# A change to a kernel

A Trainium2 kernel in Tile. Each change is traced through the code before it is run; then its result is given, and at the end why.

## The inputs

From the reference program:

~~~python
D_MODEL = 1024
BATCH = 1
SEQ = 1024
DEPTH = 2
DEC_BATCH = 8
DEC_SEQ = 1
PAST_LEN = 1024
PAGE_SIZE = 128
N_MIXERS = 2
N_A = (DEPTH + 1) // 2
N_B = DEPTH // 2
D_RNN = D_MODEL
LRU_BLOCKS = 4
LRU_BW = D_RNN // LRU_BLOCKS
LRU_C = 8.0
CONV_W = 4
N_HEADS = 16
N_KV = 4
GROUP = N_HEADS // N_KV
HEAD_DIM = 64
Q_DIM = N_HEADS * HEAD_DIM
KV_DIM = N_KV * HEAD_DIM
QKV_DIM = Q_DIM + 2 * KV_DIM
WINDOW = 128
BLOCK = WINDOW
D_FF = 4 * D_MODEL
RMS_EPS = 1e-6
NEG_INF = -1e30
kernel_name = "hybrid_rglru_swa_sink_decoder_step"
_drawn_inputs = setup_inputs
def setup_inputs(seed: int = 0) -> dict:
    key = jax.random.key(seed)
    ks = jax.random.split(key, 24)
    f32 = jnp.float32
    w_buf = min(WINDOW, PAST_LEN)
    def nrm(k, shape, scale):
        return jax.random.normal(k, shape, f32) * scale
    u = jax.random.uniform(ks[15], (N_A, D_RNN), f32, minval=0.9, maxval=0.999)
    a_base = u ** (1.0 / LRU_C)
    lam = jnp.log(a_base) - jnp.log1p(-a_base)
    return {
        "x_prompt": nrm(ks[0], (BATCH, SEQ, D_MODEL), 1.0),
        "x_sample": nrm(ks[1], (DEC_BATCH, DEC_SEQ, D_MODEL), 1.0),
        "state_rglru_h": nrm(ks[2], (N_A, DEC_BATCH, D_RNN), 0.5),
        "state_rglru_conv": nrm(ks[3], (N_A, DEC_BATCH, CONV_W - 1, D_RNN), 1.0),
        "cache_swa_k": nrm(ks[4], (N_B, DEC_BATCH, w_buf, N_KV, HEAD_DIM), 1.0),
        "cache_swa_v": nrm(ks[5], (N_B, DEC_BATCH, w_buf, N_KV, HEAD_DIM), 1.0),
        "norm_mix_g": 1.0 + nrm(ks[6], (DEPTH, D_MODEL), 0.02),
        "norm_mlp_g": 1.0 + nrm(ks[7], (DEPTH, D_MODEL), 0.02),
        "lru_w_in": nrm(ks[8], (N_A, D_MODEL, 2 * D_RNN), D_MODEL ** -0.5),
        "lru_conv_w": nrm(ks[9], (N_A, CONV_W, D_RNN), CONV_W ** -0.5),
        "lru_conv_b": nrm(ks[10], (N_A, D_RNN), 0.01),
        "lru_w_a": nrm(ks[11], (N_A, LRU_BLOCKS, LRU_BW, LRU_BW), LRU_BW ** -0.5),
        "lru_b_a": nrm(ks[12], (N_A, D_RNN), 0.01),
        "lru_w_x": nrm(ks[13], (N_A, LRU_BLOCKS, LRU_BW, LRU_BW), LRU_BW ** -0.5),
        "lru_b_x": nrm(ks[14], (N_A, D_RNN), 0.01),
        "lru_lambda": lam,
        "lru_w_out": nrm(ks[16], (N_A, D_RNN, D_MODEL), D_RNN ** -0.5),
        "attn_w_qkv": nrm(ks[17], (N_B, D_MODEL, QKV_DIM), D_MODEL ** -0.5),
        "attn_q_norm": 1.0 + nrm(ks[18], (N_B, HEAD_DIM), 0.02),
        "attn_k_norm": 1.0 + nrm(ks[19], (N_B, HEAD_DIM), 0.02),
        "attn_sinks": nrm(ks[20], (N_B, N_HEADS), 0.5),
        "attn_w_out": nrm(ks[21], (N_B, Q_DIM, D_MODEL), Q_DIM ** -0.5),
        "mlp_w_up": nrm(ks[22], (DEPTH, D_MODEL, D_FF), D_MODEL ** -0.5),
        "mlp_w_down": nrm(ks[23], (DEPTH, D_FF, D_MODEL), 0.7 * D_FF ** -0.5),
    }
def setup_inputs(seed=0):
    import zlib
    import numpy as np
    out = dict(_drawn_inputs(seed))
    spreads = {}
    factors = {'norm_mlp_g': 2.911,
     'lru_b_a': 25.613,
     'lru_b_x': 8.0,
     'attn_q_norm': 45.392,
     'attn_k_norm': 7.856,
     'attn_sinks': 200.0}
    for name, (base, spread) in spreads.items():
        noise = np.random.default_rng([zlib.crc32(name.encode()), seed]).standard_normal(out[name].shape)
        drawn = base * np.exp(spread * noise) if base else spread * noise
        out[name] = __import__('jax').numpy.asarray(drawn.astype(out[name].dtype))
    for name, factor in factors.items():
        out[name] = (out[name] * factor).astype(out[name].dtype)
    return out
~~~

## The kernel

This version passes the check below. Parts that the changes do not touch are left out, as marked.

~~~python
import math
from contextlib import ExitStack
import numpy as np
import concourse.bass as bass
import concourse.tile as tile
from concourse import mybir
from concourse._compat import with_exitstack
F32 = mybir.dt.float32
F32R = mybir.dt.float32r
AF = mybir.ActivationFunctionType
ALU = mybir.AluOpType
PSUM = bass.MemoryType.PSUM
P = 128
# ... lines 14 to 17 left out
T = SEQ + NS
CH = T // 3
NCH = 3
DFF = 4096
NB = SEQ // P
# ... lines 23 to 29 left out
QT = T // 4
KCOLS = [slice(c * CH, (c + 1) * CH) for c in range(NCH)]
QCOLS = [slice(0, 3 * P), slice(3 * P, 6 * P), slice(6 * P, T)]
# ... lines 33 to 37 left out
VEC = {}
# ... lines 39 to 53 left out
def trunk(ctx: ExitStack, tc: tile.TileContext, I, O):
    nc = tc.nc
    pe, act, dve, pool, sp = nc.tensor, nc.scalar, nc.vector, nc.gpsimd, nc.sync
    cp = ctx.enter_context(tc.tile_pool(name="cp", bufs=1))
    ap = ctx.enter_context(tc.tile_pool(name="ap", bufs=33))
    wp = ctx.enter_context(tc.tile_pool(name="wp", bufs=12))
    rp = ctx.enter_context(tc.tile_pool(name="rp", bufs=2))
    small = {}
    open_small = ctx.enter_context(ExitStack())
    psum = {}
    open_banks = ctx.enter_context(ExitStack())
    rs = {}
    def swap_banks(name):
        open_banks.close()
        psum["pool"] = open_banks.enter_context(tc.tile_pool(name=name, bufs=8, space=PSUM, reuse_waits="tile"))
    swap_banks("p0")
    def swap_small(name, bufs, width=CH):
# ... lines 71 to 73 left out
        small["pool"] = open_small.enter_context(tc.tile_pool(name=name, bufs=bufs, reuse_waits="tile"))
# ... lines 75 to 81 left out
    def W(s="w"):
        return wp.tile([P, T], F32, tag="W", name=nm(s))
    def S(s="s", n=CH):
        t = small["pool"].tile([P, small["width"]], F32, tag="S", name=nm(s))
        return t if n == small["width"] else t[:, :n]
    BANKS = {"N": 1, "P": 3, "S": 2, "T": 1, "O": 1}
    ring = ["P", "P", "P", "S", "S", "T", "O"]
    turn = [0]
    def B(tag=None):
        if tag is None:
            tag = ring[turn[0] % len(ring)]
            turn[0] += 1
        return psum["pool"].tile([P, 512], F32, tag=tag, bufs=BANKS[tag], name=nm("b" + tag))
# ... lines 95 to 100 left out
    def r_(x):
        return x.bitcast(F32R)
    def cs(c):
        return c if isinstance(c, slice) else slice(c * CH, (c + 1) * CH)
# ... lines 105 to 113 left out
    def V(n, m=0):
        o, _ = VEC[n]
# ... lines 116 to 121 left out
    def fetch(n):
        while len(raws) < min(n, len(units)):
            name, j, src, _ = units[len(raws)]
# ... lines 125 to 129 left out
            elif name[:2] == "ds" and j >= 2:
# ... lines 131 to 133 left out
            with ExitStack() as s:
                if name[:2] == "ds":
                    s.enter_context(tc.issue_after(last[("ds" if j else "dn") + name[2:]]))
                if name in ("k", "q") and j == 0:
                    s.enter_context(tc.issue_after(last["ds0"]))
                ins = sp.dma_start(raws[-1][:, 0:src.shape[1]], src).ins
                if j == 34 or name[:2] == "ds":
                    last[name] = ins
    def split_unit(raw, alloc, eng, parts=1):
        hi, lo = alloc("wh"), alloc("wl")
        for q in range(parts):
            sl = slice(q * D // parts, (q + 1) * D // parts)
            act.copy(r_(hi[:, sl]), raw[:, sl])
            eng.tensor_tensor(r_(lo[:, sl]), raw[:, sl], hi[:, sl], ALU.subtract)
        return hi, lo
    units = []
    loaded = {}
    def add_units(name, src, n, alloc=lambda j: W):
        for j in range(n):
            units.append((name, j, src[j], alloc(j)))
    for o in [("x", m) for m in range(4)] + LRU:
        if o[0] == "g":
            units.append(("gate", o[1], I["w_gate"][o[1]], W))
        elif o[0] in "xo":
            m = o[1] + (8 if o[0] == "x" else 0)
            units.append(("in", m, I["w_in"][m], W))
    add_units("wo0", I["w_out0"], 8, lambda j: W if j < 6 else A)
    for layer in range(2):
# ... lines 162 to 165 left out
        add_units(f"ds{layer}", I[f"w_dn{layer}"][8 * NCK:], 2 * (NPAIR - NSP[layer]), lambda j: W)
        if layer == 0:
            for n, t in (("k", 0), ("q", 0), ("v", 0), ("v", 1), ("q", 1), ("q", 2), ("q", 3), ("k", 1),
                         ("q", 4), ("q", 5), ("q", 6), ("q", 7)):
                units.append((n, t, I["w_qkv"][{"q": 0, "k": 8, "v": 10}[n] + t], W))
            add_units("wo1", I["w_out1"], 8, lambda j: A if j in (2, 4) else W)
    index = {(n, j): k for k, (n, j, _, _) in enumerate(units)}
    nloaded = [0]
    def ensure(k):
        while nloaded[0] <= min(k, len(units) - 1):
            n, j, _, alloc = units[nloaded[0]]
# ... lines 177 to 182 left out
    def unit(n, j, ahead=2):
        k = index[(n, j)]
        for _ in range(ahead):
# ... lines 186 to 188 left out
        return loaded.pop((n, j))
# ... lines 190 to 192 left out
    def mm_steps(outs, w, xs, chunks, col=lambda k: k * P, ks=None):
        nk = len(xs)
        for k in ks or range(nk):
            for a, (wt, xt) in enumerate(passes(w if isinstance(w, tuple) else w[k], xs[k])):
                for o, c in zip(outs, chunks):
                    last["mm"] = pe.matmul(o, lhsT=r_(wt[:, col(k):col(k) + P]), rhs=r_(xt[:, cs(c)]),
                                           start=(k == 0 and a == 0), stop=(k == nk - 1 and a == 2)).ins
            yield
    def run(steps):
        for _ in steps:
# ... lines 203 to 205 left out
    def banks3(tag=None):
        return [B(tag)[:, :CH] for _ in range(NCH)]
    def proj(w, xs, **kw):
        for c in range(NCH):
            o = B()[:, :CH]
            mm_group([o], w, xs, [c], **kw)
            yield c, o
    last = {}
    def proj_many(ws, xs, evac, cols):
        for c in range(NCH):
            for i, w in enumerate(ws):
                sl = cols[i][c]
                o = B()[:, :sl.stop - sl.start]
                mm_group([o], w, xs, [sl])
                evac(i, c, o)
    def split_act_dve(hi, lo, src, sl, eng=dve):
        act.copy(r_(hi[:, sl]), src)
        eng.tensor_tensor(r_(lo[:, sl]), src, hi[:, sl], ALU.subtract)
    def block_sums(ps, s, w):
        hi, lo = S("shi"), S("slo")
        act.copy(r_(hi), s)
        dve.tensor_tensor(r_(lo), s, hi, ALU.subtract)
        pe.matmul(ps, lhsT=r_(w), rhs=r_(hi), start=True, stop=False)
        pe.matmul(ps, lhsT=r_(w), rhs=r_(lo), start=False, stop=True)
    class SumSq:
        def __init__(self, eng=dve):
            self.eng = eng
            self.last = None
            self.parts = []
        def add(self, x, m):
            s = S("sq")
            sq = act.activation(s, x, AF.Square).ins
            if m in (0, M8 - 1) or (m == M8 // 2 and self.eng is not dve):
                self.parts.append(s)
            else:
                eng = self.eng if m < M8 // 2 else dve
                self.last = eng.tensor_tensor(self.parts[-1], self.parts[-1], s, ALU.add).ins
            return sq, self.last
        def total(self, ps):
# ... lines 245 to 247 left out
            block_sums(ps, s, ones)
    def rstd_m2(ps, out=None):
        r0, q = S("r0"), S("q")
        act.activation(q, ps, AF.Ln, bias=eps)
        act.activation(r0, q, AF.Exp, scale=-0.5)
        last["rstd"] = act.activation(q, r0, AF.Square).ins
        dve.scalar_tensor_tensor(q, ps, eps, q, ALU.add, ALU.mult)
# ... lines 255 to 257 left out
    def token_factors(ssq, out=None):
        ps = B("N")[:, :CH]
        with tc.high_priority():
            ssq.total(ps)
            return rstd_m2(ps, out)
# ... lines 263 to 270 left out
    def down_steps(w, srcs, xs, gname, hs, before=None, after=None, col=lambda m, k: k * P, early=0):
        for c in range(NCH):
# ... lines 273 to 279 left out
            for m in range(M8):
                if before:
                    before(m, c)
                o, ks = (held[m], range(early, M8)) if m < len(held) else (B("P" if held and m == 3 else None)[:, :CH], None)
# ... lines 284 to 292 left out
    def entry_steps(w, srcs, xs, gname, r, spill, before, after, early=(), grow=None):
        stats = []
        for c in range(NCH):
            ssq = SumSq()
            held, full = [], []
            if c == 0 and early:
                held = banks3("P") + [B("N")[:, :CH]]
# ... lines 300 to 303 left out
            for m in range(M8):
                if m == 4 and stats:
                    factors(stats.pop(), B("N"))
                before(m, c)
                o, ks = (held[m], (M8 - 1,)) if m < len(held) else (B("P" if held and m in (4, 5) else None)[:, :CH], None)
# ... lines 309 to 325 left out
        rs["late"] = stats.pop()
    def factors(stat, ps):
        ssq, out = stat
        ssq.total(ps[:, :CH])
        rstd_m2(ps[:, :CH], out)
# ... lines 331 to 343 left out
    H0, H1 = slice(0, HALF), slice(HALF, T)
    def op_of(src, alloc, n):
        t = alloc("op")
        act.copy(r_(t[:, 0:n]), src)
        dve.tensor_tensor(r_(t[:, n:2 * n]), src, t[:, 0:n], ALU.subtract)
        return t[:, 0:n], t[:, n:2 * n]
    def op_at(hi, lo):
        act.copy(r_(hi), lo)
        dve.tensor_tensor(r_(lo), lo, hi, ALU.subtract)
        return hi, lo
    class TokenOps:
# ... lines 355 to 360 left out
        def early(self, m):
# ... lines 362 to 367 left out
            if m % 2 == 0:
                dve.tensor_tensor(e[:, H0], e[:, H1], e[:, H0], ALU.subtract)
            else:
                dve.tensor_tensor(e[:, H1], o[:, H1], e[:, H1], ALU.subtract)
# ... lines 372 to 379 left out
        def T2(self, e, o, j):
            dve.tensor_tensor(e[:, H1], o[:, H1], e[:, H0], ALU.subtract)
            return op_of(e[:, H1], A, HALF)
        def T1(self, e, o, j):
            return op_of(e[:, H0], A if j else W, HALF)
        def T4(self, e, o, j):
            dve.tensor_tensor(o[:, H0], o[:, H0], e[:, H1], ALU.subtract)
# ... lines 387 to 398 left out
    SUMS = {"S1": ("A21", "A22", ALU.add), "S2": ("S1", "A11", ALU.subtract),
            "S3": ("A11", "A21", ALU.subtract), "S4": ("A12", "S2", ALU.subtract)}
    class PairWeights:
        def __init__(self, layer):
            self.layer = layer
            self.builds = []
            for key in dict.fromkeys((kind, q) for kind, q, _ in PROG):
# ... lines 406 to 409 left out
            self.src = {}
            self.ops = {}
            self.n = 0
        def source(self, key, name):
            kind, q = key
            if key not in self.src:
                n = f"{kind}{self.layer}"
                ensure(index[n, 2 * q + 1])
                x, y = loaded.pop((n, 2 * q)), loaded.pop((n, 2 * q + 1))
                w = P * (4 if kind == "up" else len(CHUNKS[self.layer][q // 4]))
                self.src[key] = {"A21": x[:, 0:w], "A11": x[:, w:2 * w], "A12": y[:, 0:w], "A22": y[:, w:2 * w], "w": w}
            src = self.src[key]
            if name not in src:
                w = src["w"]
                x, y, op = SUMS[name]
                x, y = self.source(key, x), self.source(key, y)
                if name in ("S1", "S3"):
                    src[name, 1] = W("ws")
                src[name] = src[("S1" if name in ("S1", "S2") else "S3"), 1][:, slice(w, 2 * w) if name in ("S2", "S4") else slice(0, w)]
                dve.tensor_tensor(src[name], x, y, op)
            return src[name]
        def build(self, upto):
            while self.n < min(upto, len(self.builds)):
# ... lines 433 to 435 left out
                else:
                    x = self.source(key, name)
                    self.ops[key, name] = op_of(x, W, self.src[key]["w"])
                self.n += 1
        def take(self, n):
            kind, q, i = PROG[n]
            k = (kind, q), BY[i][0]
            self.build(self.builds.index(k) + 1)
            return self.ops.pop(k)
# ... lines 445 to 451 left out
    def product(d, first, w, xs):
        n = len(xs)
        for j, (xh, xl) in enumerate(xs):
            for a, (wt, xt) in enumerate(((w[0], xh), (w[0], xl), (w[1], xh))):
                for b in range(2):
                    ins = pe.matmul(d[:, 512 * b:512 * b + QT], lhsT=r_(wt[:, j * P:j * P + P]),
                                    rhs=r_(xt[:, QT * b:QT * b + QT]),
                                    start=first and j == 0 and a == 0, stop=j == n - 1 and a == 2,
                                    skip_group_check=not first).ins
        return ins
    def ahead_of_up(tok, pw, m):
        if 1 <= m <= 3:
            pw.build((0, 2, 7, 11)[m])
        tok.early(m)
    def load(src, n):
        t = A("tl")
        pool.dma_start(t[:, n:2 * n], src)
        return t[:, 0:n], t[:, n:2 * n]
    PLACE = {n: slice(k * HALF, (k + 1) * HALF) for k, n in enumerate(("B11", "T3", "B21", "B22", "T1", "T2", "T4"))}
    class Ahead:
        def __init__(self, layer):
            self.sums = hsum[layer]
            self.chunks = CHUNKS[layer]
            self.left = {c: [(BY[i][1], p) for i in ORDER for p in ks if p != KEPT[layer]] for c, ks in enumerate(self.chunks)}
# ... lines 476 to 478 left out
        def fetch(self, c, upto, step):
            done = self.count[c] - len(self.left[c])
            for _ in range(max(0, min(upto - done, len(self.left[c])))):
                name, p = self.left[c].pop(0)
                self.raw.append((step, c, name, load(self.sums[p][:, PLACE[name]], HALF)))
        def split(self, step):
            with tc.issue_after(last["copy"]):
                while self.raw and self.raw[0][0] <= step - 4:
                    _, c, name, t = self.raw.pop(0)
                    self.ops[c][name].append(op_at(*t))
    def sums_of(e, o, to):
# ... lines 490 to 494 left out
        dve.tensor_tensor(t[:, H0], e[:, H1], e[:, H0], ALU.subtract)
        dve.tensor_tensor(e[:, H1], o[:, H1], e[:, H1], ALU.subtract)
        dve.tensor_tensor(t[:, H1], o[:, H1], t[:, H0], ALU.subtract)
# ... lines 498 to 500 left out
        dve.tensor_tensor(o[:, H0], o[:, H0], t[:, H1], ALU.subtract)
        yield
        put(6, o[:, H0])
    def sums_kept(e, o, ops):
        t = small["pool"].tile([P, T], F32, tag="U", name=nm("ts"))
        def put(name, src):
            ops[name].append(op_of(src, A, HALF))
        dve.tensor_tensor(t[:, H0], e[:, H1], e[:, H0], ALU.subtract)
        dve.tensor_tensor(t[:, H1], o[:, H1], t[:, H0], ALU.subtract)
# ... lines 510 to 514 left out
        dve.tensor_tensor(o[:, H0], o[:, H0], t[:, H1], ALU.subtract)
        yield
        put("B11", e[:, H0])
        dve.tensor_tensor(e[:, H1], o[:, H1], e[:, H1], ALU.subtract)
# ... lines 519 to 523 left out
    def mlp_products(layer, tok, pw, r, spill, acc, gnext, after):
# ... lines 525 to 530 left out
        def last_tile(k):
            lo, hi = A("hdl"), A("hdh")
            pool.dma_start(lo, hid[layer][k])
            return hi, lo
        for n, (kind, q, i) in enumerate(PROG):
# ... lines 536 to 539 left out
            if n == 6:
                factors(rs.pop("late"), DB("Y"))
# ... lines 542 to 546 left out
            wt = pw.take(n)
            first = up and q < 2
            final = (kind, q) in LASTS
            if i == 1:
# ... lines 551 to 556 left out
                st[q] = {2: DB("X" if first and q == 1 else "Y"), "g": DB("G"), "e": eo[0], "o": eo[1]}
            z = st[q]
            alone = i in (1, 2, 7) or (i == 3 and (first or final))
            if alone and i in (3, 7):
                z[i] = DB("Y" if first and q == 0 or final and i == 3 else "X")
            d = z["g"] if i in (1, 5, 6) else z[7] if i == 4 else z.get(i, z["g"])
            with ExitStack() as s:
                if final and i != 1:
                    s.enter_context(tc.issue_after(last["product"]))
                last["product"] = product(d, alone, wt, (tok if up else ahead).ops[x] if up else ahead.ops[q // 4][x])
            e, o, g = z["e"], z["o"], inner(z["g"])
            e0, e1, o0, o1 = [quarters(t[:, h]) for t in (e, o) for h in (H0, H1)]
            if i in (1, 6, 5) or i == 3:
                t, f = {1: (e0, g), 6: (o0, g), 5: (o1, g), 3: (e1, inner(d))}[i]
                with tc.high_priority():
                    last["copy"] = act.copy(t, f).ins
            if i == 2:
                dve.tensor_tensor(e0, inner(d), e0, ALU.add)
            elif i == 5:
# ... lines 576 to 578 left out
            elif i == 4:
# ... lines 580 to 587 left out
            elif ready:
# ... lines 589 to 594 left out
            if i == (4 if 3 in z else 3):
                if up and q == KEPT[layer]:
                    stores.append(sums_kept(e, o, ahead.ops[0]))
                elif up and q < nsp:
                    stores.append(sums_of(e, o, hsum[layer][q]))
                del st[q]
            pw.look(n)
# ... lines 602 to 607 left out
            elif not up:
# ... lines 609 to 612 left out
                else:
                    if k < rest:
                        raw.append(last_tile(k))
                    if k in (11, 15, 19, 23) and raw:
                        with tc.issue_after(last["copy"]):
                            hs.append(op_at(*raw.pop(0)))
# ... lines 619 to 621 left out
        hn = [(A("hh"), A("hl")) for _ in range(M8)] if gnext else None
        run(down_steps(lambda m: ws, hs, xs, gnext, hn, after=after, col=lambda m, k: m * P))
        return hn
    def attention(hs):
# ... lines 626 to 640 left out
        def take_out(o):
            s, x = S("sq"), S("x")
            act.activation(s, o, AF.Square)
            act.copy(x, o)
            return s, x
        def qk_norm(sx, gcol):
            s, x = sx
            st = B("N")[:, :CH]
# ... lines 649 to 652 left out
        kst = {}
        qs = {}
        lower, upper = slice(0, P // 2), slice(P // 2, P)
        def parts(x):
            hi = S("hi")
            act.copy(r_(hi), x)
            dve.tensor_tensor(r_(x), x, hi, ALU.subtract)
# ... lines 660 to 667 left out
        def q_take(t, c, ps):
# ... lines 669 to 671 left out
            if c == 0:
                qs[t] = (A("q0"), A("q1"))
            s, hi, lo = S("sq", n), S("hi", n), S("lo", n)
            act.activation(s, ps, AF.Square)
            act.activation(r_(hi), ps, AF.Identity, scale=qg[:, 0:1])
            dve.scalar_tensor_tensor(r_(lo), ps, qg[:, 0:1], hi, ALU.mult, ALU.subtract)
            if c == 2:
                for u in range(2):
                    h = slice(64 * u, 64 * u + 64)
                    dve.tensor_copy(qblk[h, :, p, u, i], ps[h, SEQ - sl.start:T - sl.start])
            for u, (own, other) in enumerate(((lower, upper), (upper, lower))):
                sp.dma_start(qs[t][u][own, sl], hi[own, :])
                sp.dma_start(qs[t][u][other, sl], lo[own, :])
            return s
        stq = {}
        def q_stats(t, c, s):
# ... lines 688 to 690 left out
            st, ss, chain = B("N"), stq.pop(t), None
            for b in (6, 7, 0, 1, 2, 3, 4, 5):
                r, j = divmod(b, 4)
                with ExitStack() as x:
                    if chain:
                        x.enter_context(tc.issue_after(chain))
                    chain = pe.matmul(st[32 * j:32 * j + 32, r * P:r * P + P], lhsT=blk[:, 0:P:4], rhs=ss[b // 3][:, b % 3 * P:b % 3 * P + P],
                                      start=True, stop=True).ins
            sb = S("sts", 256)
            act.copy(sb, st[:, 0:256])
            def rest():
                for r in range(2):
                    pe.transpose(st[:, 256 + r * P:256 + r * P + P], sb[:, r * P:r * P + P], ident)
                sums = st[:, 256:512].rearrange("p (b x) -> p b x", x=32)[:, :, 0:32:16]
                y, x, q = (fac[t % 3][:, 2 * NB * k:2 * NB * k + 2 * NB].rearrange("p (b u) -> p b u", u=2) for k in range(3))
                factors_of(y, x, sums, q)
            if t:
                rest()
            return rest
        stats0 = []
        def q_evac(t, c, ps):
            s = q_take(t, c, ps)
            if c < 2:
                q_stats(t, c, s)
            else:
                stats0.append(lambda: stats0.append(q_stats(t, c, s)))
        def k_evac(p, c, sx):
            if c == 0:
                kst[p] = [(A("kh"), A("kl")) for _ in range(2)]
            k = qk_norm(sx, kg[:, 0:1])
            if c == 2:
                o = 2 * CH
                kout = S("kout")
                pool.tensor_copy(kout[:, :P], k[:, SEQ - P - o:SEQ - o])
                sp.dma_start(O["k"][p], kout[:, :P])
                pool.tensor_copy(ks[:, p, :], k[:, SEQ - o:T - o])
            for n, x in enumerate(parts(k)):
                for u, own in enumerate((lower, upper)):
                    for half in (lower, upper):
                        sp.dma_start(kst[p][u][n][half, cs(c)], x[own, :])
        done = {("q", 0), ("k", 0)}
        def proj_steps(tag, w, cols, take, evac):
            ps = [B("P")[:, :sl.stop - sl.start] for sl in cols]
            for k in range(M8):
                for a, (wt, xt) in enumerate(passes(w, hs[k])):
                    for c, sl in enumerate(cols):
                        pe.matmul(ps[c], lhsT=r_(wt[:, k * P:k * P + P]), rhs=r_(xt[:, sl]),
                                  start=(k == 0 and a == 0), stop=(k == M8 - 1 and a == 2))
                    yield
            sx = [take(c, o) for c, o in enumerate(ps)]
            yield
            for c in range(NCH):
                evac(c, sx[c])
                yield
            done.add(tag)
        v_tiles = [(W("vh"), W("vl")) for _ in range(2)]
        vnew = tc.dram_tile([2, D], F32, name="vnew")
        def vblk(b, p):
            return [x[:, b * P:b * P + P] for x in v_tiles[p]]
        def v_proj():
            w = [unit("v", 0, 1), unit("v", 1, 1)]
            def mms(o, sl):
                n = 0
                for k in range(M8):
                    wh, wl = w[k // 4]
                    xh, xl = hs[k]
                    ws = slice((k % 4) * 256, (k % 4) * 256 + 256)
                    for xt, wt in ((xh, wh), (xh, wl), (xl, wh)):
                        pe.matmul(o, lhsT=r_(xt[:, sl]), rhs=r_(wt[:, ws]), start=(n == 0), stop=(n == 3 * M8 - 1))
                        n += 1
            for b2 in range(NB // 2):
                ps = B("S")
                for j in range(2):
                    b = 2 * b2 + j
                    mms(ps[:, j * 256:j * 256 + 256], slice(b * P, b * P + P))
                for p in range(2):
                    hi, lo = [x[:, 2 * b2 * P:2 * b2 * P + 2 * P].rearrange("p (b d) -> p b d", b=2) for x in v_tiles[p]]
                    v = ps.rearrange("p (b q d) -> p b q d", b=2, q=2)[:, :, p, :]
                    act.copy(r_(hi), v)
                    dve.tensor_tensor(r_(lo), v, hi, ALU.subtract)
                if b2 > 1:
                    stats0.pop()()
                if b2 == 3:
                    vo = S("vo")
                    act.copy(vo[:, :256], ps[:, 256:512])
                    sp.dma_start(O["v"], vo[:, :256])
            ps = B("T")
            mms(ps[:NS, :256], slice(SEQ, T))
            vo = S("vo")
            act.copy(vo[:NS, :256], ps[:NS, :256])
            sp.dma_start(vnew.rearrange("h (n j) -> (h n) j", n=4), vo[:NS, :256])
        bias2 = A("bias")
        ses = [W("se"), W("se")]
        ses = [x[:, h * 514:h * 514 + 514].rearrange("p (u k) -> p u k", u=2) for x in ses for h in range(2)]
        outs = {}
        ohl = {}
        srcs = [None] * M8
        STEPS = [(t, b) for t in range(8) for b in range(NB)]
        WAVE = [(k, m) for k in range(4) for m in range(3)] + [(0, 3)]
        WAVE += [(4, 0), (4, 1), (4, 2), (1, 3), (5, 0), (5, 1), (5, 2), (2, 3), (3, 3), (4, 3), (5, 3)] + [(6, m) for m in range(4)]
        osm = aux[:, 2 * P:2 * P + 8 * NS].rearrange("p (t n) -> p t n", t=8)
        live = {}
        def heads(t):
            p, i = divmod(t, 4)
            return [(2 * p + u) * 4 + i for u in range(2)]
        def stage_a(j):
            t, b = STEPS[j]
            p, i = divmod(t, 4)
            se, dn, s = ses[j % 4], den[j % 4], B("S")
            hd = heads(t)
            k0 = max(b - 1, 0) * P
            n = P if b == 0 else 2 * P
            f = fac[t % 3]
            for u in range(2):
                o = (j % 2) * 512 + u * 256
                pool.tensor_scalar(bias2[:, o + 256 - n:o + 256], distM[:, 256 - n:256], f[:, 2 * NB + 2 * b + u:2 * NB + 2 * b + u + 1],
                                   0.25 * SLOPES[hd[u]], ALU.mult, ALU.mult)
            pool.tensor_copy(se[:, :, 256], nsink[:, hd[0]:hd[1] + 1:4])
            for u in range(2):
                for a, y in enumerate(kst[p][u]):
                    pe.matmul(s[:, u * 256:u * 256 + 256], lhsT=r_(qs[t][u][:, b * P:b * P + P]), rhs=r_(y[:, k0:k0 + 256]),
                              start=(a == 0), stop=(a == 1))
            for u in range(2):
                o = (j % 2) * 512 + u * 256 + 256
                dve.tensor_tensor_reduce(
                    se[:, u, 256 - n:256], s[:, u * 256:u * 256 + n], bias2[:, o - n:o],
                    scale=f[:, 2 * b + u:2 * b + u + 1], scalar=nsink[:, hd[u]:hd[u] + 1], op0=ALU.add, op1=ALU.min, accum_out=dn[:, u:u + 1])
                act.activation(se[:, u, 256 - n:257], se[:, u, 256 - n:257], AF.Exp, scale=-1.0,
                               bias=dn[:, u:u + 1], accum_out=dn[:, 2 + u:3 + u])
            dve.reciprocal(dn[:, 2:4], dn[:, 2:4])
            for u in range(2):
                e = se[:, u, 256 - n:256]
                pool.tensor_scalar(e, e, dn[:, 2 + u:3 + u], 0.0, ALU.mult, ALU.add)
        def stage_b(j):
            b = STEPS[j][1]
            se, pt = ses[j % 4], B("T")
            first = 1 if b == 0 else 0
            for h in range(first, 2):
                for u in range(2):
                    pe.transpose(pt[:, h * 256 + u * P:h * 256 + u * P + P], se[:, u, h * P:h * P + P], ident)
            pw = W("pt")
            hi, lo = pw[:, 0:512], pw[:, 512:1024]
            d = slice(256 * first, 512)
            act.copy(r_(hi[:, d]), pt[:, d])
            dve.tensor_tensor(r_(lo[:, d]), pt[:, d], hi[:, d], ALU.subtract)
            live["pt", j] = (hi, lo)
        def stage_c(j):
            t, b = STEPS[j]
            p = t // 4
            if b == 0 and t < 6:
                outs[t] = A("o")
            elif b == 0:
                srcs[t] = ohl[t] = (A("oh"), A("ol"))
            if b % 2 == 0:
                live["o"] = B("O")
            op = live["o"]
            hi, lo = live.pop(("pt", j))
            first = 1 if b == 0 else 0
            o = op[:, (b % 2) * 256:(b % 2) * 256 + 256]
            n = 0
            for h in range(first, 2):
                vh, vl = vblk(b - 1 + h, p)
                d = slice(h * 256, h * 256 + 256)
                for x, y in ((vh, hi), (vh, lo), (vl, hi)):
                    pe.matmul(o, lhsT=r_(x), rhs=r_(y[:, d]), start=(n == 0), stop=(n == 3 * (2 - first) - 1))
                    n += 1
            if b % 2 == 1:
                dst = slice((b - 1) * P, (b + 1) * P)
                for u in range(2):
                    h = slice(64 * u, 64 * u + 64)
                    src = op[h, :].rearrange("p (b u q) -> p b u q", b=2, u=2)[:, :, u, :]
                    d = [x[h, dst].rearrange("p (b q) -> p b q", b=2) for x in ((outs[t],) if t < 6 else ohl[t])]
                    if t < 6:
                        (dve.tensor_copy if u else act.copy)(d[0], src)
                    else:
                        last["o"] = act.copy(r_(d[0]), src).ins
                        dve.tensor_tensor(r_(d[1]), src, d[0], ALU.subtract)
        kc, vc, zs = [], [], []
        def load_cache():
            z = S("z")
            sp.dma_start(z[:, 129:257], I["dist_s"])
            zs.append(z)
            for p in range(2):
                kt = A("kc")
                kv = kt[:, :D].rearrange("p (n j) -> p n j", n=NS)
                sp.dma_start(kv[:, :, 0:127], I["k_cache"][p])
                dve.tensor_copy(kv[:, :, 127], ks[:, p, :])
                sp.dma_start(O["ks"][p], kt[:, :D])
                kc.append(kv)
            for h in range(2):
                vt = A("vc")
                vv = vt[:, :D].rearrange("p (n j) -> p n j", n=4)
                for part in (slice(0, 112), slice(112, 127)):
                    sp.dma_start(vv[part], I["v_cache"][part, 4 * h:4 * h + 4, :])
                sp.dma_start(vt[127:128, :D], vnew[h:h + 1, :])
                sp.dma_start(O["vs"][h], vt[:, :D])
                vc.append(vv)
        def samples():
            sq = S("sq")
            pads = [S("qn") for _ in range(2)]
            slots = [x[:, 24:280].rearrange("p (k y) -> p k y", y=32)[:, :, 0:8] for x in pads]
            for x in pads:
                pool.memset(x[:, 0:280], 0.0)
            dve.tensor_tensor(sq[:, :P], qrow, qrow, ALU.mult)
            for g, x in enumerate(slots):
                dve.tensor_scalar(x, qrow[:, g * 64:g * 64 + 64].rearrange("p (k e) -> p k e", e=8), qg[:, 0:1], None, ALU.mult)
            dd = cp.tile([P, 5], F32, name="dd")
            st = B("N")
            for u in range(2):
                pe.matmul(st[:, P:P + 1], lhsT=sq[:, :P], rhs=halves[:, u:u + 1], start=u == 0, stop=u == 1)
            factors_of(dd[:, 2:3], dd[:, 3:4], st[:, P:P + 1], dd[:, 4:5])
            dve.tensor_scalar(dd[:, 3:4], dd[:, 3:4], -0.25, None, ALU.mult)
            def stacked(o, moving):
                chain = last["mm"]
                for s in range(4):
                    for j in range(4):
                        k = 4 * j + s
                        at = 24 + 32 * (k % 8) - 8 * s
                        with tc.issue_after(chain):
                            chain = pe.matmul(o[32 * j:32 * j + 32, :P], lhsT=pads[k // 8][:, at:at + 32], rhs=moving(*divmod(k, 2)),
                                              start=s == 0, stop=s == 3).ins
            yield from range(12)
            stacked(st, lambda n, p: kc[p][:, n, :])
            z = zs[0]
            dve.tensor_scalar(z[:, 129:257], z[:, 129:257], V("slope_row"), dd[:, 3:4], ALU.mult, ALU.mult)
            dve.tensor_copy(z[:, 128:129], nsink_row)
            yield
            dve.tensor_tensor_reduce(z[:, 0:P], st[:, :P], z[:, 129:257], scale=dd[:, 2:3], scalar=nsink_row[:, 0:1],
# ... lines 919 to 924 left out
            st3 = B("N")
            pe.transpose(st3[:, :P], e[:, :P], ident)
            for g, x in enumerate(slots):
                dve.tensor_copy(x, st3[:, g * 64:g * 64 + 64].rearrange("p (k e) -> p k e", e=8))
            yield from range(6)
            st4 = B("N")
# ... lines 931 to 936 left out
            for p in range(2):
                for u in range(2):
                    h = slice(64 * u, 64 * u + 64)
                    dve.tensor_copy(osm[h, 4 * p:4 * p + 4, :], sv[h, :, p, u, :].rearrange("p n i -> p i n"))
        with tc.issue_after(last["copy"]):
# ... lines 942 to 947 left out
                    yield from proj_steps(("k", 1), unit("k", 1, 1), KCOLS, lambda c, o: take_out(o), lambda *a: k_evac(1, *a))
                yield from proj_steps(("q", t), unit("q", t, 1 if t < 7 else 0), QCOLS, lambda *a, t=t: q_take(t, *a),
                                      lambda *a, t=t: q_stats(t, *a))
        def split_o(t, sl):
            if t not in ohl:
                srcs[t] = ohl[t] = (A("oh"), A("ol"))
            split_act_dve(ohl[t][0], ohl[t][1], outs[t][:, sl], sl)
        def between(m, c):
            if c < 0 or (m, c) == (4, 0):
                need(m + 1, False)
            if m > 4 and c == 0:
                need(min(m + 2, M8))
            if (m, c) == (6, 0):
                load_cache()
            if (m, c) == (0, 1):
                side.append(samples())
            if (m, c) == (0, 2):
                for t in range(8):
                    split_act_dve(ohl[t][0], ohl[t][1], osm[:, t, :], slice(SEQ, T))
        side = []
        fill = filler()
        def take(n):
            for _ in range(n):
                next(fill, None)
        NJ = 8 * NB
        WHEN = (44, 47, 49, 54, 60)
        AHEAD, T0, T1, TF, J0, JS = 2, 24, 7, 3.6, 52, 46
        take(T0)
        for j in range(AHEAD):
            stage_a(j)
            take(T1)
        for j in range(NJ):
            if j + AHEAD < NJ:
                while ("q", STEPS[j + AHEAD][0]) not in done:
                    take(1)
                stage_a(j + AHEAD)
            if j == J0:
                run(fill)
                xs, need, grow, fill = out_proj("wo1", srcs, spill, "g_mlp1", None, spill1, before=between, after=ahead(1), early=WAVE)
            if JS <= j < JS + 6:
                split_o(j - JS, cs(0))
            if j in WHEN:
                ensure(index["wo1", WHEN.index(j)])
            if j == J0 + 5:
                grow(2)
            if J0 + 4 <= j < J0 + 7:
                split_o(j - J0 - 4, slice(CH, SEQ))
            n = int((j + 1) * TF) - int(j * TF) if j < J0 else 3 if j < J0 + 8 else 4
            take(n // 2)
            stage_b(j)
            if j < J0 + 8:
                take(n - n // 2)
            stage_c(j - 1) if j > 0 else None
            if j >= J0 + 8:
                take(n - n // 2)
        take(4)
        stage_c(NJ - 1)
        for t in range(3, 6):
            with tc.issue_after(last["o"]):
                split_o(t, slice(CH, SEQ))
        for n, _ in enumerate(fill):
            with tc.issue_after(last["mm"]):
                for s in side:
                    next(s, None)
        return xs
    warm, wo = S("warm"), B("N")
    pool.memset(warm[:, :P], 1.0)
    for _ in range(9):
        pe.matmul(wo[:, :P], lhsT=warm[:, :P], rhs=warm[:, :P], start=True, stop=True)
    xs = [A("x") for _ in range(M8)]
    raws += [A("raw") for _ in range(2)]
    order = {}
    def queue(eng, op, *a, **kw):
        with ExitStack() as s:
            if eng in order:
                s.enter_context(tc.issue_after(order[eng]))
            order[eng] = op(*a, **kw).ins
    def put_x(eng, ms, c):
        for m in ms:
            queue(eng, eng.dma_start, xs[m][:, cs(c)], I["xT"][m][:, cs(c)])
    def put_w(q):
        queue(sp, sp.dma_start, raws[q // 2][:, 512 * (q % 2):512 * (q % 2) + 512], I["w_first"][q])
    put_x(act, (1, 2, 3), 0)
    put_x(sp, (0,), 0)
    put_w(0)
    put_w(1)
    put_x(sp, (4,), 0)
    put_w(2)
    put_w(3)
    with tc.issue_after(order[sp]):
        fetch(4)
    for c in (1, 2):
        put_x(sp, range(M8), c)
    order.pop(act)
    pin_tables()
    act.copy(r_(ones), ones)
    hs = [(A("hh"), A("hl")) for _ in range(M8)]
    gw = 4 * M8
    dve.tensor_scalar(vec[:, :gw], vec[:, :gw], -0.5, None, ALU.mult)
    sp8 = cp.tile([P, M8], F32, name="sp8")
    nsp8 = cp.tile([P, M8], F32, name="nsp8")
    soft = S("soft")
    lam, with_e, with_z = VV("lam"), soft[:, 0:M8], soft[:, M8:2 * M8]
    act.activation(with_e, lam, AF.Abs)
    act.activation(with_e, with_e, AF.Exp, scale=-1.0)
    order[pool] = pool.tensor_scalar(with_z, with_e, 1.0, 2.0, ALU.mult, ALU.add).ins
    put_x(pool, (5, 6, 7), 0)
    dve.reciprocal(with_z, with_z)
    with tc.issue_after(order[pool]):
# ... lines 1057 to 1068 left out
    def tokens(c, ms):
        for m in ms:
            x, (hi, lo), g = xs[m][:, cs(c)], hs[m], V("g_mix0", m)
            queue(act, act.activation, r_(hi[:, cs(c)]), x, AF.Copy, scale=g)
            queue(dve, dve.scalar_tensor_tensor, r_(lo[:, cs(c)]), x, g, hi[:, cs(c)], ALU.mult, ALU.subtract)
    def squares(c):
        ssq = SumSq()
        with tc.issue_after(order[act]), tc.issue_after(order[dve]):
# ... lines 1077 to 1080 left out
    def factor(ssq, c):
        with tc.issue_after(last["mm"]):
# ... lines 1083 to 1090 left out
    sp.dma_start(O["conv"][:, :, 3:19].rearrange("p m (k n) -> p m k n", k=2), cst[:, :, 1:3, :])
# ... lines 1092 to 1100 left out
    def conv_evac(m, c, o):
        if c == 0:
            xrc[m] = (A("xr"), (W if m in IN_W else A)("xc"))
        xr, xc = xrc[m]
        with tc.high_priority():
            last["xr", m] = dve.tensor_tensor(xr[:, cs(c)], o, rx[:, cs(c)], ALU.mult).ins
        act.activation(xc[:, cs(c)], xr[:, cs(c)], AF.Identity, scale=V("cw3", m), bias=V("cb", m))
    def conv(m):
        xr, xc = xrc.pop(m)
        with tc.issue_after(last["xr", m if m < 6 else 6]):
# ... lines 1111 to 1113 left out
        pool.dma_start(O["conv"][:, m, 19:27], xr[:, SEQ:T])
        pool.dma_start(O["conv"][:, m, 0:3], xr[:, SEQ - 3:SEQ])
        hi, lo = A("xch"), A("xcl")
        split_act_dve(hi, lo, xc, slice(0, T))
        xcs[m] = (hi, lo)
# ... lines 1119 to 1122 left out
    def xr_first():
        wf = [tuple(W("w") for _ in range(2)) for _ in range(2)]
        first = [wf[k // 4] for k in range(M8)]
        at = [lambda k, u=u: k // 2 % 2 * 512 + u * 256 + k % 2 * P for u in range(2)]
        ws = [first, first]
        nloaded[0] = 2
        pair = [B()[:, :CH] for _ in range(2)]
        for q in range(4):
            tokens(0, (2 * q,))
            sl = slice(512 * (q % 2), 512 * (q % 2) + 512)
            hi, lo = wf[q // 2]
            queue(act, act.copy, r_(hi[:, sl]), raws[q // 2][:, sl])
            queue(dve, dve.tensor_tensor, r_(lo[:, sl]), raws[q // 2][:, sl], hi[:, sl], ALU.subtract)
            tokens(0, (2 * q + 1,))
            for k in (2 * q, 2 * q + 1):
                for u in range(2):
                    mm_group([pair[u]], first, hs, [0], ks=(k,), col=at[u])
        with tc.issue_after(order[act]), tc.issue_after(order[dve]):
            ws += [unit("in", 8 + m, 3 - m) for m in (2, 3)]
        tokens(1, range(M8))
        pending = [(0, 0, pair[0]), (1, 0, pair[1])]
# ... lines 1144 to 1148 left out
        def group(m, c, ssq=None):
            o = B()[:, :CH]
            for k, _ in enumerate(mm_steps([o], ws[m], hs, [c], **({"col": at[m]} if m < 2 else {}))):
# ... lines 1152 to 1157 left out
        with tc.issue_after(last["mm"]):
# ... lines 1159 to 1173 left out
    def gates(kb):
        w = unit("gate", kb, 3)
        xk = [xcs.pop(2 * kb), xcs.pop(2 * kb + 1)]
        for mm in range(2):
            for g, b in ((1, "bx"), (0, "ba")):
                ri = A("ri")
                for c, o in proj(w, xk, col=lambda k: k * 512 + g * 256 + mm * P):
                    with tc.high_priority():
                        last["gate"] = act.activation(ri[:, cs(c)], o, AF.Sigmoid, bias=V(b, 2 * kb + mm)).ins
# ... lines 1183 to 1185 left out
    def recur(kb):
# ... lines 1187 to 1189 left out
        with tc.issue_after(last["gate"]):
# ... lines 1191 to 1200 left out
    def scans(kb):
        for m in (2 * kb, 2 * kb + 1):
            r, i, t = rr.pop((m, 0)), rr.pop((m, 1)), ys[m]
            with tc.issue_after(last["xr", 6 if kb else 5]):
# ... lines 1205 to 1208 left out
            pool.dma_start(O["h"][:, m, :], t[:, SEQ - 1:T])
    gos = {}
    def gate_out(m):
        y = ys.pop(m)
# ... lines 1213 to 1217 left out
        hi, lo = A("goh"), A("gol")
        split_act_dve(hi, lo, y, slice(0, T))
        gos[m] = (hi, lo)
# ... lines 1221 to 1229 left out
    def ahead(layer):
        pw = rs[layer] = PairWeights(layer)
        def f(m):
            if m == 0:
                rs["tok"] = TokenOps(rs["tok"])
            ahead_of_up(rs["tok"], pw, m)
        return f
    def mlp(layer, r, spill, gnext, after):
        swap_banks(f"pu{layer}")
        return mlp_products(layer, rs.pop("tok"), rs.pop(layer), r, None, spill, gnext, after)
    r0 = A("rt")
    xs, need, _, steps = out_proj("wo0", gl, I["xT"], "g_mlp0", r0, spill0, before=lambda m, c: need(m + 1), after=ahead(0))
# ... lines 1242 to 1246 left out
    def store(m, c):
        sp.dma_start(O["y"][m][:, cs(c)], xd[m][:, cs(c)])
    mlp(1, rs["r1"], spill1, None, store)
_OUT_SHAPES = {
# ... lines 1251 to 1333 left out
def _build(arrays):
    import concourse.bacc as bacc
    nc = bacc.Bacc("TRN2", target_bir_lowering=False, num_devices=1)
    I = {n: nc.dram_tensor(n, a.shape, mybir.dt.from_np(a.dtype), kind="ExternalInput").ap() for n, a in arrays.items()}
    O = {n: nc.dram_tensor("o_" + n, s, F32, kind="ExternalOutput").ap() for n, s in _OUT_SHAPES.items()}
    with tile.TileContext(nc) as tc:
        trunk(tc, I, O)
# ... lines 1341 to 1361 left out
~~~

## The check

Each version is built for the chip and then run in the instruction-level simulator with its race detector on. The run must end, and the outputs must be finite and agree with the reference within bounds. A version can fail by a data race, a semaphore race, a deadlock, NaN or inf, wrong values, a read of memory that it has not written, or a refusal by the build. The simulator fills memory that was never written with NaN and refuses most reads of bytes that still belong to an earlier tile. Tile gives a tile its slot at its first write; tiles of one tag take their slots in the order in which the code first writes them, while other ready work may be reordered; a deadlock over slots is found when the kernel is built.

## Change 1, to the kernel above

~~~diff
--- before.py
+++ after.py
@@ -806,9 +806,10 @@
                 pool.tensor_scalar(bias2[:, o + 256 - n:o + 256], distM[:, 256 - n:256], f[:, 2 * NB + 2 * b + u:2 * NB + 2 * b + u + 1],
                                    0.25 * SLOPES[hd[u]], ALU.mult, ALU.mult)
             pool.tensor_copy(se[:, :, 256], nsink[:, hd[0]:hd[1] + 1:4])
-            for u in range(2):
-                for a, y in enumerate(kst[p][u]):
-                    pe.matmul(s[:, u * 256:u * 256 + 256], lhsT=r_(qs[t][u][:, b * P:b * P + P]), rhs=r_(y[:, k0:k0 + 256]),
+            for a, y in enumerate(kst[p][0]):
+              for u in range(2):
+                h=slice(64*u,64*u+64)
+                pe.matmul(s[:, u * 256:u * 256 + 256], lhsT=r_(qs[t][u][h, b * P:b * P + P]), rhs=r_(y[h, k0:k0 + 256]),
                               start=(a == 0), stop=(a == 1))
             for u in range(2):
                 o = (j % 2) * 512 + u * 256 + 256
~~~

### Trace

1. The diff has one hunk, in `stage_a`. The score matmuls' loops swap: `a` (hi and lo keys) is now outer and `u` inner. Keys come from `kst[p][0]` for both `u`. Both operands are cut to `h=slice(64*u,64*u+64)`, so the contraction is 64 rows instead of 128. The output is still `s[:, u*256:u*256+256]`, in one `B("S")` tile. Flags stay `start=(a == 0), stop=(a == 1)`. No tag, allocation or explicit wait changes.

2. Operand shapes. lhsT is `qs[t][u][h, b*P:b*P+P]`, [64, 128]; rhs is `y[h, k0:k0+256]`, [64, 256]; the output is [128, 256] fp32, 1 KiB per partition. Both inputs start at partition 0 for u=0 and at 64 for u=1, so the row positions agree and are legal. The last trip has b=7, so k0=768 and the read ends at 1024, inside T. For b=0 the read is 0:256, as before. Bounds close.

3. Who writes the rows read? `q_take` sends `hi[own, :]` to `qs[t][u][own, sl]` and `lo[own, :]` to `qs[t][u][other, sl]`. For u=0 rows 0-63 hold head 0's hi; for u=1 rows 64-127 hold head 1's hi. The residual halves are no longer read. `k_evac` fills both halves of `kst[p][u][n]` from `x[own, :]`. All bytes read are therefore written, and the DMA-to-matmul dependencies are tracked through the tiles. No unwritten read arises.

4. Are the u=1 keys the right ones? `kst[p][0][n][upper]` received `x[lower, :]`, the first KV head of pair p. Head u=1 needs `kst[p][1]`, which was filled from `x[upper, :]`. So every odd-u score uses another head's keys. These values are finite but wrong for every t and b.

5. Accumulation for j=0. `B("S")` is [P, 512] F32, 2048 bytes, exactly one bank, and the output covers all four quadrants. Issue order is now (a0,u0), (a0,u1), (a1,u0), (a1,u1). The first sets the bits of columns 0-255. The second has start, which per the Trainium skill's PSUM page clears the bits of the whole 2 KiB bank in the quadrants written, then sets those of columns 256-511. The third has no start and finds clear bits on columns 0-255, so it overwrites q·k_hi with q·k_lo. The fourth accumulates properly. Head u=0 thus keeps only the small residual product. The old order closed u=0 before u=1 started; this one does not.

6. Could a group check refuse that interleaving? `product` passes `skip_group_check=not first`, so some check exists. In that code it is lifted for matmuls that never start their group. Whether the check also refuses a start beside an open group at disjoint columns is not shown by the printed lines. This remains a risk and is not the basis of the verdict.

7. Which array rows do the four matmuls use? Before, each had K=128 and the full array, so no two ran in separate row tiles. Now u=0 occupies rows 0-63 and u=1 rows 64-127: different row tiles of one tiling mode. They alternate back to back on the tensor queue and all write the same bank and the same four quadrants. Does queue order protect them? The TensorE page says matmuls start and complete in program order, but matmuls in distinct row groups run concurrently. The PSUM page says two TensorE writes from different row tiles into one bank × quadrant collide, raising PSUM_COLLISION at 4 or more fp32 columns; here there are 256. Disjoint columns do not help.

8. Does Tile add a wait between them? Both writers are tensor instructions, for which same-bank pairs get queue order only, and that is not enough across row tiles. Nothing in the loop puts another engine between (a0,u0) and (a0,u1), and both outputs are in one tile `s`. The same pair recurs at every step, for example j=30 (t=3, b=6, k0=640) and j=63 (t=7, b=7, k0=768). The conflict follows to a failure.

9. Neighbours. `pe.transpose` in `stage_b` and the PV matmuls in `stage_c` use full rows and other tiles, tags T and O. The DVE read of `s` still waits on its writers. No slot order changes, so no deadlock arises.

10. Ranking. The unordered row-tile writes into one bank are met at the first `stage_a`, during the run. The wrong keys and the lost partial sum are certain too, but the wrong keys show only when outputs are compared. A refusal by the group check is not shown by the printed lines. The forecast is a PSUM bank conflict between the two row tiles, with wrong values as the runner-up.

Verdict before the run: it fails with a data race (chance of passing: 2 in 100).

### Result

The version failed with a data race.

~~~text
PsumBankConflict: PSUM bank conflict (core 0): PE WRITE(bS1350_11980) and the earlier PE WRITE(bS1350_11980) both use PSUM bank 3, partitions 0-31, and nothing orders them: the earlier instruction is PE instruction #7817 and engine PE is only synchronized with PE instructions through #7670. PSUM collision: two Tensor Engine matmuls from different row tiles (stationary operands at SBUF partitions 0 and 64, tiling mode 64x128) write the same PSUM bank quadrant (partitions 0-127 and 0-127) without ordering. The PE array runs different row tiles of one tiling mode concurrently; on trn2 this is NRT error 1004 (PSUM_COLLISION) at 4 or more fp32 columns per matmul and silently wrong sums at 1-2 columns.
Prior Instruction I-11984 :  PE Matmult wait:S[DVE_49]>=1191 out=[dt.float32@bS1350_11980_set:[[512, 128], [1, 256]]] in=[dt.float32r@kh1292_11387_set:[[1032, 64], [1, 256]], dt.float32r@q01301_11437_set:[[1032, 64], [1, 128]]] start_tensor_calc=True stop_tensor_calc=False tile_size=(64, 128) tile_position=(0, 0)  update:S[PE_49]++1
Current Instruction I-11985 :  PE Matmult wait:S[DMAHW0_49]>=528 out=[dt.float32@bS1350_11980_set+256:[[512, 128], [1, 256]]] in=[dt.float32r@kh1292_11387_set+66048:[[1032, 64], [1, 256]], dt.float32r@q11302_11438_set+66048:[[1032, 64], [1, 128]]] start_tensor_calc=True stop_tensor_calc=False tile_size=(64, 128) tile_position=(64, 0)  update:S[PE_49]++1
~~~

## Trying a fix

Steps 7 and 8: #7817 (I-11985, row tile 64) and I-11984 (row tile 0) write `bS1350_11980`, bank 3. Each row tile needs its own bank. Steps 4 and 5 also hold: keys need `kst[p][u]`. Step 3's unread residuals need a place on their head's rows.

~~~diff
--- before.py
+++ after.py
@@ -680,7 +680,6 @@
                     h = slice(64 * u, 64 * u + 64)
                     dve.tensor_copy(qblk[h, :, p, u, i], ps[h, SEQ - sl.start:T - sl.start])
-            for u, (own, other) in enumerate(((lower, upper), (upper, lower))):
-                sp.dma_start(qs[t][u][own, sl], hi[own, :])
-                sp.dma_start(qs[t][u][other, sl], lo[own, :])
+            for x, y in zip(qs[t], (hi, lo)):
+                sp.dma_start(x[:, sl], y[:, :])
             return s
         stq = {}
@@ -797,5 +796,5 @@
             t, b = STEPS[j]
             p, i = divmod(t, 4)
-            se, dn, s = ses[j % 4], den[j % 4], B("S")
+            se, dn, s = ses[j % 4], den[j % 4], [B("S"), B("S")]
             hd = heads(t)
             k0 = max(b - 1, 0) * P
@@ -807,13 +806,13 @@
                                    0.25 * SLOPES[hd[u]], ALU.mult, ALU.mult)
             pool.tensor_copy(se[:, :, 256], nsink[:, hd[0]:hd[1] + 1:4])
-            for a, y in enumerate(kst[p][0]):
-              for u in range(2):
-                h=slice(64*u,64*u+64)
-                pe.matmul(s[:, u * 256:u * 256 + 256], lhsT=r_(qs[t][u][h, b * P:b * P + P]), rhs=r_(y[h, k0:k0 + 256]),
-                              start=(a == 0), stop=(a == 1))
+            for a in range(4):
+                for u in range(2):
+                    h = slice(64 * u, 64 * u + 64)
+                    pe.matmul(s[u][:, 0:256], lhsT=r_(qs[t][a % 2][h, b * P:b * P + P]), rhs=r_(kst[p][u][a // 2][h, k0:k0 + 256]),
+                              start=(a == 0), stop=(a == 3))
             for u in range(2):
                 o = (j % 2) * 512 + u * 256 + 256
                 dve.tensor_tensor_reduce(
-                    se[:, u, 256 - n:256], s[:, u * 256:u * 256 + n], bias2[:, o - n:o],
+                    se[:, u, 256 - n:256], s[u][:, 0:n], bias2[:, o - n:o],
                     scale=f[:, 2 * b + u:2 * b + u + 1], scalar=nsink[:, hd[u]:hd[u] + 1], op0=ALU.add, op1=ALU.min, accum_out=dn[:, u:u + 1])
                 act.activation(se[:, u, 256 - n:257], se[:, u, 256 - n:257], AF.Exp, scale=-1.0,
~~~

Each head keeps one row tile and one bank, so neither a collision nor a cleared bit remains; four 64-row products restore both residuals and the right keys. The bank total stays eight. The risk is slots: one step now needs both S banks, and an output-projection group may hold one. Head 0's remaining matmuls are ready work that may pass head 1's first write, so a deadlock is unlikely. Left-out readers of `qs` are a smaller risk. Chance of passing: 80 in 100.

The patched version passed the check.

The pass confirms that one bank per row tile removes the conflict and that two S banks per step build without deadlock; the patched version was not run on a chip. It cures the fault and gives up the spare S bank for the next step's scores. The key and `q_take` hunks were not tested alone. The cause misreads a number: "the earlier instruction is PE instruction #7817" belongs to I-11984. That no left-out line reads `qs` was a guess.

## Why change 1 failed

The deciding rule is in the Trainium skill's PSUM page: two TensorE writes from different row tiles of one tiling mode may not meet unordered in one bank × quadrant. Before the change each score matmul spanned all 128 rows, so no second row tile existed. On trn2 the pair would do harm: the page measured error 1004 at 4 or more fp32 columns, and here there are 256.

The trace in hindsight. The forecast was right. Steps 7 and 8 decided it. The failing pair starts at column 0 of keys and queries, so b = 0, which fits step 10.

The build did not refuse the version before this pair was met, which removes step 6's doubt as far as a build refusal goes. How a group check would treat the later (a1,u0) matmul stays not run.

The wrong key head (step 4), the partial sum lost because the second `start` clears its bits (step 5) and the unread query residuals (step 3) were not run as faults of their own. The patched version has none of them: it reads `kst[p][u]`, gives each head its own bank, and adds the residual products from `qs[t][1]`.

To carry over. When a change slices a matmul's contraction rows so that neighbouring matmuls start at different SBUF partitions, check that no two such row tiles write the same PSUM bank and quadrant without a wait, even at disjoint columns. When it also interleaves their accumulation groups, check whose bits each `start` clears. Check too what the rows cut away used to contribute.
